# A change to a kernel

A Trainium2 kernel in raw Bass. Each change is traced through the code before it is run; then its result is given, and at the end why.

## The inputs

From the reference program:

~~~python
D_MODEL = 1024
BATCH = 1
SEQ = 256
DEPTH = 2
MEM_LEN = 256
MIX_WIDTH = D_MODEL
SSM_WIDTH = D_MODEL // 4
SSM_GROUP = 16
SSM_GROUPS = SSM_WIDTH // SSM_GROUP
SSM_STATE = 64
SSM_DT_MIN = 1e-3
SSM_DT_MAX = 1e-1
RET_HEADS = 4
RET_HEAD_DIM = D_MODEL // 16
RET_WIDTH = RET_HEADS * RET_HEAD_DIM
RET_CHUNK = 128
ROPE_BASE = 10000.0
SB_HEADS = 8
SB_HEAD_DIM = D_MODEL // 16
SB_WIDTH = SB_HEADS * SB_HEAD_DIM
SB_BLOCK = 128
IN_COLS = SSM_WIDTH + 4 * RET_WIDTH + 3 * SB_WIDTH
CROSS_HEADS = 4
CROSS_HEAD_DIM = D_MODEL // CROSS_HEADS
D_FF = ((8 * D_MODEL // 3 + 255) // 256) * 256
N_EXPERTS = 8
TOP_K = 2
N_DENSE = (DEPTH + 1) // 2
N_MOE = DEPTH // 2
NORM_EPS = 1e-6
GN_EPS = 1e-6
kernel_name = "hybrid_s5_retention_stickbreak_moe"
F32 = jnp.float32
~~~

The reference program's inputs, by name, type and shape:

~~~text
x: float32 [1, 256, 1024]
mem: float32 [1, 256, 1024]
mix_norm_w: float32 [2, 1024]
w_in: float32 [2, 1024, 2816]
ssm_lambda_re: float32 [2, 16, 64]
ssm_lambda_im: float32 [2, 16, 64]
ssm_b_re: float32 [2, 16, 64, 16]
ssm_b_im: float32 [2, 16, 64, 16]
ssm_c_re: float32 [2, 16, 16, 64]
ssm_c_im: float32 [2, 16, 16, 64]
ssm_d: float32 [2, 256]
ssm_log_dt: float32 [2, 16]
ssm_w_glu: float32 [2, 256, 256]
mix_out_gain: float32 [2, 1024]
w_out: float32 [2, 1024, 1024]
cross_norm_w: float32 [2, 1024]
mem_norm_w: float32 [1024]
w_cross_q: float32 [2, 1024, 1024]
w_cross_kv: float32 [2, 1024, 2048]
w_cross_o: float32 [2, 1024, 1024]
ffn_norm_w: float32 [2, 1024]
w_dense_gu: float32 [1, 1024, 5632]
w_dense_down: float32 [1, 2816, 1024]
w_router: float32 [1, 1024, 8]
w_expert_gu: float32 [1, 8, 1024, 5632]
w_expert_down: float32 [1, 8, 2816, 1024]
final_norm_w: float32 [1024]
~~~

## The kernel

This version passes the check below. Parts that the changes do not touch are left out, as marked.

~~~python
import math
from contextlib import ExitStack
import numpy as np
import concourse.bass as bass
from concourse import mybir
F32 = mybir.dt.float32
F32R = mybir.dt.float32r
I32 = mybir.dt.int32
ACT = mybir.ActivationFunctionType
ALU = mybir.AluOpType
AX_X = mybir.AxisListType.X
P = 128
D = 1024
S = 256
DEPTH = 2
KC = D // P
TT = S // P
EPS = 1e-6
SSM_W = 256
NT = 8
RH = 4
SH = 8
DH = 64
CH = 4
F = 2816
NJ = F // 256
NE = 8
SLOTS = 11
JOBS_E = 6 * NJ
SLOT = 1024
STAGES = 3
ROUND = 128
MASKED = -30000.0
TWO_PI_HI = 6.28125
TWO_PI_LO = 2 * math.pi - 6.28125
ROUNDER = 12582912.0
CONST = {}
_at = 0
for _name, _w in (("ident", 128), ("tri_ge", 128), ("ones", 128), ("tri_lt", 128), ("iota", 128),
                  ("group_mask", 128), ("neg_mask", 384), ("mask_bias", 384), ("decay", RH * 256),
                  ("rope_cos", 128), ("rope_sin", 128), ("first_key", 8), ("half", 128)):
    CONST[_name] = (_at, _at + _w)
    _at += _w
CONST_W = _at
ROW = {}
# ... lines 46 to 56 left out
ROWS = _at
def constants():
    c = np.zeros((P, CONST_W), np.float32)
    def put(name, a):
        c[:, CONST[name][0]:CONST[name][1]] = a.reshape(P, -1)
# ... lines 62 to 66 left out
    put("iota", np.tile(p, (P, 1)))
# ... lines 68 to 81 left out
    put("first_key", np.tile(8.0 - np.arange(8), (P, 1)))
# ... lines 83 to 86 left out
    def full(name, l, cb):
        jobs.extend([(name, l, cb, kq) for kq in range(4)])
    def swiglu(name):
        out = []
        for step in range(NJ + 2):
            if step < NJ:
                out += [(name + "_gu", step, kq) for kq in range(4)]
            if step >= 2:
                out += [(name + "_down", step - 2, k) for k in range(2)]
        return out
# ... lines 97 to 108 left out
def plan_banks():
    uses, count = {}, [0] * 8
    def use(bank, *key):
        uses[key] = (bank, count[bank])
        count[bank] += 1
    turn = [0]
    def rot(*key, among=range(8)):
        use(among[turn[0] % len(among)], *key)
        turn[0] += 1
# ... lines 118 to 149 left out
        turn[0] = 0
# ... lines 151 to 193 left out
    before = list(count)
    def expert(r):
        use(6, "xg", r, 0)
        use(7, "xg", r, 1)
        for step in range(NJ):
            use(2 + step % 2, "egu", r, step)
            use(4 + step % 2, "ehT", r, step)
        for n in range(2):
            use(n, "ey", r, n)
        for i in range(4):
            use((0, 1, 4, 5)[i], "eo", r, i)
    expert(0)
    per_expert = [count[b] - before[b] for b in range(8)]
    for b in range(8):
        count[b] = before[b] + NE * per_expert[b]
    turn[0] = 0
    for i in range(4):
        rot("scT", 1, i)
    expert(1)
    return uses, per_expert
def swiglu_order(engine, expert):
    _, blocks = plan_jobs()
    no = {k[0][7:] + str(k[1:]): n for n, k in enumerate(blocks)}
    items = [(float(i), "block", i) for i in range(JOBS_E)]
    for j in range(NJ):
        gu = no["gu" + str((j, 3))] + STAGES
        turn = no["down" + str((j - 1, 1))] if 1 <= j < NJ - 1 or (j == NJ - 1 and not expert) else \
            no["gu" + str((1, 3))] if j == 0 else no["down" + str((NJ - 3, 1))]
        turned = turn + STAGES
        if engine == "scalar":
            items.append((gu - 0.5, "silu", j))
            items.append((turned - (1.3 if j == NJ - 2 else 0.4), "hidden", j))
        else:
            items.append((gu + 0.5, "gated", j))
            items.append((turned - 0.3 if j == NJ - 2 else turned + 0.5, "hidden", j))
    return items
def expert_order(engine):
    items = swiglu_order(engine, True)
    if engine == "scalar":
        items += [(20.5, "scatter_matrix", 0), (-0.6, "gathered", 0)]
        items += [(JOBS_E + 1.5, "result", 0), (JOBS_E + 1.6, "result", 1)]
    else:
        items += [(-1.4, "tokens", 0), (-0.5, "tokens_rest", 0)]
        items += [(JOBS_E + 5.6 + 0.1 * (i % 2) + i // 2, "scattered", i) for i in range(4)]
    return items
SCALAR_DENSE, VECTOR_DENSE = swiglu_order("scalar", False), swiglu_order("vector", False)
SCALAR_EXPERT, VECTOR_EXPERT = expert_order("scalar"), expert_order("vector")
def schedule(items):
    return sorted(items, key=lambda x: x[0])
N_ROW_LOADS = 8 * DEPTH + 2
N_SSM_LOADS = 7
IN_COLS = {"u": 0, "rqk": 256, "rvg": 768, "sq": 1280, "sk": 1792, "sv": 2304}
def trunk(nc, a, out):
    jobs, expert_jobs = plan_jobs()
    job_no = {k: n for n, k in enumerate(jobs)}
    ejob_no = {k: n for n, k in enumerate(expert_jobs)}
    BASE = len(jobs)
    uses, per_expert = plan_banks()
    with ExitStack() as ctx:
        def sb(name, *shape, dt=F32):
            return ctx.enter_context(nc.sbuf_tensor(name, [P, *shape], dt))
        def sem(name):
            return ctx.enter_context(nc.semaphore(name))
        ps = ctx.enter_context(nc.psum_tensor("ps", [P, 8, 512], F32))
        split_at = -(-nc.sbuf_base // 32) * 32
        zone_b = sb("zone_b", NT, 2, S)
        ring = sb("ring", SLOTS, SLOT)
        w_hi = sb("w_hi", STAGES, SLOT, dt=F32R)
        w_lo = sb("w_lo", STAGES, SLOT, dt=F32R)
        h_hi = sb("h_hi", 2, 2, S, dt=F32R)
        h_lo = sb("h_lo", 2, 2, S, dt=F32R)
        x_hi = nc.alloc_sbuf_tensor_at("x_hi", [P, KC, S], F32R, offset=split_at)
        x_lo = nc.alloc_sbuf_tensor_at("x_lo", [P, KC, S], F32R, offset=split_at + 4 * KC * S)
        h = sb("h", TT, D)
        hs = sb("hs", TT, D)
        xT = sb("xT", KC, S)
        yT = sb("yT", KC, S)
        memT = sb("memT", KC, S)
        ckv = sb("ckv", 2, 2048)
        consts = sb("consts", CONST_W)
        rows_in = sb("rows_in", P)
        ldt = sb("ldt", DEPTH, NT)
        cols = sb("cols", P + DEPTH * NT)
        braw = sb("braw", 2, NT, 16)
        craw = sb("craw", 2, 2, 2, 64)
        wglu = sb("wglu", 2, 256)
        wrt = sb("wrt", KC, NE)
        sp = sb("sp", 20, DEPTH * NT)
        stat = sb("stat", 64)
        flag = sb("flag", 1, dt=I32)
        rot_tab = sb("rot_tab", 2, NT, S)
        zone_s = sb("zone_s", 6144)
        ptmp = sb("ptmp", 2, S)
        eps = sb("eps", 1)
        cstat = sb("cstat", 4)
        def c(name):
            return consts[:, CONST[name][0]:CONST[name][1]]
        ident, ones = c("ident"), c("ones")
        def col(name, l, i):
            r = ROW[name, l] + i
            return cols[:, r:r + 1]
        kT = ckv[:, 0, :].rearrange("p (c s) -> p c s", c=KC)
        vr = ckv[:, 1, :].rearrange("p (t d) -> p t d", t=TT)
        rqkT = ckv[:, 0, 0:1024].rearrange("p (c s) -> p c s", c=4)
        rvg = ckv[:, 0, 1024:2048].rearrange("p (t d) -> p t d", t=TT)
        rsc = ckv[:, 1, 0:768].rearrange("p (b s) -> p b s", b=2)
        ro = ckv[:, 1, 768:1280].rearrange("p (t d) -> p t d", t=TT)
        ro2 = ckv[:, 1, 1280:1792].rearrange("p (t d) -> p t d", t=TT)
        rqk = yT[:, 4:8, :].rearrange("p (t q) s -> p t (q s)", t=TT)
        rtmp = yT[:, 0:2, :].rearrange("p (x q) s -> p x (q s)", x=2)
        sqT = zone_s[:, 0:1024].rearrange("p (c s) -> p c s", c=4)
        skT = zone_s[:, 1024:2048].rearrange("p (c s) -> p c s", c=4)
        sv = zone_s[:, 2048:3072].rearrange("p (t d) -> p t d", t=TT)
        sa = zone_s[:, 3072:3840].rearrange("p (b s) -> p b s", b=2)
        slf = xT[:, 0:3, :].rearrange("p c s -> p (c s)").rearrange("p (b s) -> p b s", b=2)
        sw = xT[:, 3:6, :].rearrange("p c s -> p (c s)").rearrange("p (b s) -> p b s", b=2)
        uT = zone_s[:, 3840:4352].rearrange("p (c s) -> p c s", c=2)
        bb = zone_s[:, 4352:4864].rearrange("p (r i x) -> p r i x", r=2, i=NT)
        BT = zone_s[:, 4864:5376].rearrange("p (f r s) -> p f r s", f=2, r=2)
        CT = zone_s[:, 5376:5888].rearrange("p (f r s) -> p f r s", f=2, r=2)
        bbt = zone_s[:, 5888:6144].rearrange("p (r i x) -> p r i x", r=2, i=NT)
        yin = hs[:, 0, :].rearrange("p (r i s) -> p r i s", r=2, i=2)
        ysc = hs[:, 1, :].rearrange("p (r i s) -> p r i s", r=2, i=2)
        vtmp = yT[:, 2:4, :]
        rot_tmp = ckv[:, 1, :].rearrange("p (x i s) -> p x i s", x=2, i=NT)
        gT = zone_b[:, 0]
        glu_s = zone_b[:, 1]
        sq_a = zone_b[:, 2]
        sq_c = zone_b[:, 4:6].rearrange("p i r s -> p (i r) s")
        rstd_a = zone_b[:, 3, 0]
        rstd_c = zone_b[:, 3, 1]
        cqT = zone_b[:, 0:4].rearrange("p i r s -> p (i r) s")
        cp = zone_b[:, 4:6].rearrange("p i r s -> p i r s")
        cpT = zone_b[:, 6:8]
        sg = zone_s[:, 0:512].rearrange("p (b s) -> p b s", b=2)
        hh = zone_s[:, 512:1536].rearrange("p (b t s) -> p b t s", b=2, t=2)
        sel = rot_tab[:, 0].rearrange("p i s -> p (i s)")
        gsel = zone_b[:, 0:4].rearrange("p i r s -> p (i r s)")
        scT = rot_tab[:, 1].rearrange("p i s -> p (i s)")
        xg = zone_s[:, 2560:3584].rearrange("p (c s) -> p c s", c=KC)
        ye = zone_s[:, 3584:4608]
        sc_cur = zone_s[:, 4608:4864]
        rt = zone_s[:, 4864:5888].rearrange("p (n x) -> p n x", n=64)
        fin_w = yT[:, 0:4, :].rearrange("p c s -> p (c s)")
        sqj = yT[:, 4:8, :].rearrange("p c s -> p (c s)")
        landed = [sem(f"slot{s}_landed") for s in range(SLOTS)]
        bank_filled = [sem(f"bank{b}_filled") for b in range(8)]
        bank_free = [sem(f"bank{b}_free") for b in range(8)]
        consts_in, x_in, mem_in, rows_landed, ssm_in, router_in, finw_in, out_done = (
            sem(n) for n in ("consts_in", "x_in", "mem_in", "rows_landed", "ssm_in", "router_in", "finw_in", "out_done"))
        dve_step, act_step, pool_step = sem("dve_step"), sem("act_step"), sem("pool_step")
        names = ("eps_ready rstd_ready hs_ready sp_dt sp_range sp_sin sp_ready bb_ready rot_ready yin_im ysc_ready "
                 "x_re x_im rqk_ready rgn_sq rgn_rstd yb_ready sa_ready slf_ready sw_ready gelu_ready glu_ready sqa_ready "
                 "sqc_ready rstda rstdc ya_T yc_T cs_max cp_exp cp_ready gate_exp gate_in sel_ready gsel_ready mask_ready "
                 "flag_ready sg_ready sc_ready h_final final_ready ring_read hi_ready lo_ready stage_read xT_hi xT_lo hT_hi hT_lo xg_raw").split()
        s = {n: sem(n) for n in names}
        def bank(key):
            return ps[:, uses[key][0], :]
        def wait_filled(eng, *key, e=None):
            b, n = uses[key]
            eng.wait_ge(bank_filled[b], n + 1 if e is None else e * per_expert[b] + (n + 1))
        def wait_taken(eng, *key, e=None):
            b, n = uses[key]
            eng.wait_ge(bank_free[b], n + 1 if e is None else e * per_expert[b] + (n + 1))
        def free(ins, *key):
            ins.then_inc(bank_free[uses[key][0]], 1)
        class Chain:
            def __init__(self, eng, sem_, base=0):
                self.eng, self.sem, self.n = eng, sem_, base
            def do(self, ins):
                ins.then_inc(self.sem, 1)
                self.n += 1
                self.settle()
            def settle(self):
                self.eng.wait_ge(self.sem, self.n)
# ... lines 369 to 387 left out
        def dense_no(k):
            return job_no[k] - job_no["dense_gu", 0, 0]
        def stage_release(blocks, fill_gu, fill_down):
            out, n = [], 0
            for k in blocks:
                if k[0].endswith("_gu") and k[2] == 3:
                    out.append(fill_gu(k[1]))
                elif k[0].endswith("_down") and k[1:] == (NJ - 1, 1):
                    out.append(fill_down)
                else:
                    n += 1
                    out.append(n)
            return out, n
# ... lines 401 to 421 left out
        def slot_of(n):
            return ring[:, n % SLOTS, :]
        def start_load(sp_, n, src):
            dst = slot_of(n)
            if len(src.shape) == 4:
                dst = dst.rearrange("p (k g f) -> p k g f", k=2, g=2)
                for g in range(2):
                    sp_.dma_start(dst[:, :, g, :], src[:, :, g, :]).then_inc(landed[n % SLOTS], 16)
            else:
                if len(src.shape) == 3:
                    dst = dst.rearrange("p (k n) -> p k n", k=src.shape[1])
                sp_.dma_start(dst, src).then_inc(landed[n % SLOTS], 16)
        def parts(key):
            return 2 if key[0].endswith("_gu") else 1
# ... lines 436 to 443 left out
        def stage_free(eng, what, e=None, r=0):
            if isinstance(what, int):
                eng.wait_ge(s["stage_read"], what if e is None else e * READS + (READS * (1 + NE * r) + what))
            else:
                wait_filled(eng, *what, e=e)
        def experts(eng, order, do):
            items = schedule(order)
            def body(e, first, last):
                mine = [(at, what, j, 0) for at, what, j in items if 0 <= at < JOBS_E]
                before = [(at - JOBS_E, what, j, -1) for at, what, j in items if at >= JOBS_E and not first]
                after = [(at + JOBS_E, what, j, 1) for at, what, j in items if at < 0 and not last]
                for _, what, j, d in sorted(mine + before + after, key=lambda x: x[0]):
                    do[what](e + d, j)
                if last:
                    for at, what, j in items:
                        if at >= JOBS_E:
                            do[what](e, j)
# ... lines 461 to 466 left out
        def _(sync):
# ... lines 468 to 473 left out
            def wait_free(k):
                if k in dense_jobs:
                    sync.wait_ge(s["lo_ready"], dense_no(k) + 1)
                elif isinstance(release[k], int):
                    sync.wait_ge(s["ring_read"], release[k])
                else:
                    wait_filled(sync, *release[k])
# ... lines 481 to 483 left out
            def expert_source(i, e):
                k = expert_jobs[i]
                one = isinstance(e, int)
                if k[0] == "expert_gu":
                    w = a["w_expert_gu"][0].rearrange("e (k p) (g f) -> p e k g f", p=P, g=2)
                    kk, f = slice(2 * k[2], 2 * k[2] + 2), slice(256 * k[1], 256 * k[1] + 256)
                    return w[:, e, kk, :, f] if one else w[:, bass.ds(e, 1), kk, :, f].rearrange("p e k g f -> p (e k) g f")
                w = a["w_expert_down"][0].rearrange("e (j k p) n -> p e j k n", p=P, k=2)
                return w[:, e, k[1], k[2]] if one else w[:, bass.ds(e, 1), k[1], k[2]]
            def expert_round(r):
                def split(e, i):
                    sync.wait_ge(s["lo_ready"], e * JOBS_E + (JOBS_E * (1 + NE * r) + i + 1))
                for i in range(SLOTS):
                    if r == 0:
# ... lines 498 to 520 left out
        def _(pe):
            seen = [0] * 8
            def claim(*key, e=None, again=False):
                b, n = uses[key]
                if e is None:
                    assert seen[b] == n, key
                    seen[b] += 1
                    if n:
                        pe.wait_ge(bank_free[b], n)
                else:
                    pe.wait_ge(bank_free[b], e * per_expert[b] + n)
                return ps[:, b, :]
            def done(mm, *key):
                mm.then_inc(bank_filled[uses[key][0]], 1)
            def arrived(key):
                n = job_no[key]
                pe.wait_ge(landed[n % SLOTS], landed_at[n])
                return slot_of(n)
            def split_block(n, i):
                pe.wait_ge(s["lo_ready"], n + 1)
                return w_hi[:, i % STAGES, :], w_lo[:, i % STAGES, :]
            def product3(dst, x, x_rest, w, w_rest, first, last):
                nc.tensor.matmul(dst, x, w, start=first, stop=False, skip_group_check=True)
                nc.tensor.matmul(dst, x_rest, w, start=False, stop=False, skip_group_check=True)
                return nc.tensor.matmul(dst, x, w_rest, start=False, stop=last, skip_group_check=True)
            def transposes_of_rows(l, which, src):
                for i in range(4):
                    bk = claim("normT", l, which, i)
                    for cc in range(2):
                        for t in range(TT):
                            o = cc * 256 + t * P
                            ch = 2 * i + cc
                            mm = nc.tensor.transpose(bk[:, o:o + P], src[:, t, ch * P:(ch + 1) * P], ident)
                    done(mm, "normT", l, which, i)
            def rows_product(keys, lhs, name, l, cb, kc=KC):
                banks = [claim(*k) for k in keys]
                for kq in range(4):
# ... lines 558 to 567 left out
            def cols_product(keys, rhs, name, l, cb):
                ws = [arrived((name, l, cb, kq)).rearrange("p (k n) -> p k n", k=2) for kq in range(4)]
                for i, key in enumerate(keys):
                    bk = claim(*key)
                    for cc in range(2):
                        m = (2 * i + cc) * P
                        for kk in range(KC):
                            mm = nc.tensor.matmul(bk[:, cc * 256:cc * 256 + 256], ws[kk // 2][:, kk % 2, m:m + P],
                                                  rhs[:, kk, :], start=(kk == 0), stop=(kk == KC - 1))
                    done(mm, *key)
            def all_taken(*keys):
                for k in keys:
                    wait_taken(pe, *k)
            def xT_written(l, which):
                all_taken(*[("normT", l, which, i) for i in range(4)])
# ... lines 583 to 591 left out
            for l in range(DEPTH):
# ... lines 593 to 639 left out
                def ret_scores(hd):
                    bk = claim("rs", l, hd)
                    p0, cc = DH * (hd % 2), hd // 2
                    nc.tensor.matmul(bk[:, 0:256], rqkT[p0:p0 + DH, 2 + cc, 0:P], rqkT[p0:p0 + DH, cc, :], start=True, stop=True)
                    mm = nc.tensor.matmul(bk[:, 256:384], rqkT[p0:p0 + DH, 2 + cc, P:256], rqkT[p0:p0 + DH, cc, P:256],
                                          start=True, stop=True)
                    done(mm, "rs", l, hd)
                def ret_out(hd):
                    wait_taken(pe, "rs", l, hd)
                    sc, o = rsc[:, hd % 2], DH * hd
                    nc.tensor.matmul(ob[:, o:o + DH], sc[:, 0:P], rvg[:, 0, o:o + DH], start=True, stop=True)
                    nc.tensor.matmul(ob[:, 256 + o:256 + o + DH], sc[:, P:256], rvg[:, 0, o:o + DH], start=True, stop=False)
                    return nc.tensor.matmul(ob[:, 256 + o:256 + o + DH], sc[:, 256:384], rvg[:, 1, o:o + DH],
                                            start=False, stop=True)
# ... lines 654 to 741 left out
                def cross_scores(hd):
                    bk = claim("cs", l, hd)
                    for t in range(TT):
                        for k in range(2):
                            mm = nc.tensor.matmul(bk[:, 256 * t:256 * t + 256], cqT[:, 2 * hd + k, t * P:(t + 1) * P],
                                                  kT[:, 2 * hd + k, :], start=(k == 0), stop=(k == 1))
                    done(mm, "cs", l, hd)
# ... lines 749 to 775 left out
                if l == 0:
                    pe.wait_ge(s["xT_hi"], 1)
                    pe.wait_ge(s["xT_lo"], 1)
                    for step in range(NJ + 2):
                        if step < NJ:
# ... lines 781 to 811 left out
                        if 1 <= step <= NJ:
                            j = step - 1
                            for t in range(TT):
                                wait_taken(pe, "gu", j, t)
                                bk = claim("hT", j, t)
                                for k in range(2):
# ... lines 818 to 835 left out
            def expert_round(r):
# ... lines 837 to 846 left out
                def gather(e):
                    for i in range(2):
                        bk = claim("xg", r, i, e=e)
                        for x in range(4):
                            ch = 4 * i + x
                            for t in range(TT):
                                mm = nc.tensor.matmul(bk[:, x * P:(x + 1) * P], hs[:, t, ch * P:(ch + 1) * P],
                                                      sel[:, bass.ds(e * 256 + t * P, P)], start=(t == 0), stop=(t == 1))
                        done(mm, "xg", r, i)
                def gate_up(e, step):
                    bk = claim("egu", r, step, e=e)
                    for kq in range(4):
                        i = ejob_no["expert_gu", step, kq]
                        w, w_rest = (x.rearrange("p (k n) -> p k n", k=2) for x in split_block(e * JOBS_E + (first + i), i))
                        for k in range(2):
                            kk = 2 * kq + k
                            mm = product3(bk, x_hi[:, kk, 0:P], x_lo[:, kk, 0:P], w[:, k, :], w_rest[:, k, :],
                                          kk == 0, kk == KC - 1)
                        if kq < 3:
                            mm.then_inc(s["stage_read"], 1)
                    done(mm, "egu", r, step)
                def down(e, j):
                    for k in range(2):
# ... lines 870 to 881 left out
                        if (j, k) != (NJ - 1, 1):
                            mm.then_inc(s["stage_read"], 1)
                def turn(e, j):
                    wait_taken(pe, "egu", r, j, e=e)
                    bk = claim("ehT", r, j, e=e)
                    for k in range(2):
                        mm = nc.tensor.transpose(bk[:, k * P:(k + 1) * P], hh[:, j % 2, 0, k * P:(k + 1) * P], ident)
                    done(mm, "ehT", r, j)
                def scatter(e):
                    for n in range(2):
                        wait_taken(pe, "ey", r, n, e=e)
                    pe.wait_ge(s["sc_ready"], e + (1 + r * NE))
                    for i in range(4):
                        t, n = i // 2, i % 2
                        bk = claim("eo", r, i, e=e)
                        mm = nc.tensor.matmul(bk, sc_cur[:, t * P:(t + 1) * P], ye[:, 512 * n:512 * n + 512],
                                              start=True, stop=True)
                        done(mm, "eo", r, i)
                def gathered(e):
                    pe.wait_ge(s["xT_hi"], e + (2 + r * NE))
                    pe.wait_ge(s["xT_lo"], e + (2 + r * NE))
                def expert(e, last):
                    for step in range(1, NJ):
# ... lines 905 to 931 left out
        def _(act):
# ... lines 933 to 946 left out
            def load_ssm(l):
                for r, n in enumerate(("ssm_b_re", "ssm_b_im")):
                    act.dma_start(braw[:, r], a[n][l].rearrange("(i g) n x -> (g n) i x", g=2)).then_inc(ssm_in, 16)
                for r, n in enumerate(("ssm_c_re", "ssm_c_im")):
                    w = a[n][l].rearrange("(f g) x n -> (g x) f n", f=2)
                    for dup in range(2):
                        act.dma_start(craw[:, :, r, dup, :], w).then_inc(ssm_in, 16)
                act.dma_start(wglu[:, :, :], a["ssm_w_glu"][l].rearrange("(k p) n -> p k n", p=P)).then_inc(ssm_in, 16)
# ... lines 955 to 957 left out
            def row_norm(src, after=None, l=None):
# ... lines 959 to 972 left out
                ch.settle()
                nc.scalar.activation(stat[:, o:o + 2], stat[:, o + 2:o + 4], ACT.Exp, scale=-0.5).then_inc(s["rstd_ready"], 1)
            act.wait_ge(s["eps_ready"], 1)
            act.wait_ge(mem_in, 32)
            row_norm(memT.rearrange("p (t c) s -> p t (c s)", t=TT))
            wait_taken(act, "cols")
            nc.scalar.activation(sp[:, 1, :], cols[:, P:P + DEPTH * NT], ACT.Exp).then_inc(s["sp_dt"], 1)
            act.wait_ge(x_in, 16)
            row_norm(h)
# ... lines 982 to 987 left out
            for l in range(DEPTH):
                if l:
                    row_norm(h, "down")
                def evacuate(key, dst, scale=None):
                    wait_filled(act, *key)
                    if scale is None:
                        free(nc.scalar.copy(dst, bank(key)), *key)
                    else:
                        free(nc.scalar.mul(dst, bank(key), scale), *key)
                def two(dst, i):
                    return dst[:, 2 * i:2 * i + 2, :].rearrange("p c s -> p (c s)")
                evacuate(("u", l), uT.rearrange("p c s -> p (c s)"))
                for i in range(NT):
                    evacuate(("bu", l, i), zone_b[:, i].rearrange("p r s -> p (r s)"))
                for name, dst, sc in (("sq", sqT, DH ** -0.5), ("sk", skT, None)):
                    for i in range(2):
                        evacuate((name, l, i), two(dst, i), sc)
                for t in range(TT):
                    wait_filled(act, "rvg", l, t)
                    ch.do(nc.scalar.copy(rvg[:, t, 0:256], bank(("rvg", l, t))[:, 0:256]))
                    ch.settle()
                    free(nc.scalar.activation(rvg[:, t, 256:512], bank(("rvg", l, t))[:, 256:512], ACT.Silu), "rvg", l, t)
                for t in range(TT):
                    evacuate(("sv", l, t), sv[:, t, :])
                for w_ in range(2):
                    evacuate(("rT", l, w_), two(rqkT, w_))
                act.wait_ge(s["rgn_sq"], l + 1)
                ch.do(nc.scalar.activation(stat[:, 40:48], stat[:, 32:40], ACT.Ln, bias=eps[:, 0:1], scale=1.0 / DH))
                ch.settle()
                nc.scalar.activation(stat[:, 48:56], stat[:, 40:48], ACT.Exp, scale=-0.5).then_inc(s["rgn_rstd"], 1)
                for step in range(SH + 1):
                    if step < SH:
# ... lines 1020 to 1063 left out
                for hd in range(CH):
# ... lines 1065 to 1070 left out
                    ch.settle()
                    nc.scalar.copy(stat[:, 63:64], stat[:, 61:62]).then_inc(s["cp_exp"], 1)
                    evacuate(("cp", l, hd), cpT[:, hd % 2].rearrange("p m s -> p (m s)"))
                row_norm(h, "o", l)
                if l == 0:
# ... lines 1076 to 1078 left out
                    def silu(j):
                        for t in range(TT):
                            wait_filled(act, "gu", j, t)
                            nc.scalar.activation(sg[:, t], bank(("gu", j, t))[:, 0:256], ACT.Silu).then_inc(s["sg_ready"], 1)
                    def hidden(j):
                        for t in range(TT):
                            wait_filled(act, "hT", j, t)
                            nc.scalar.copy(h_hi[:, j % 2, :, t * P:(t + 1) * P],
                                           bank(("hT", j, t))[:, 0:256].rearrange("p (k s) -> p k s", k=2)).then_inc(s["hT_hi"], 1)
                    def hi_block(i):
                        n = job_no[dense_jobs[i]]
                        act.wait_ge(landed[n % SLOTS], landed_at[n])
                        if i >= STAGES:
                            stage_free(act, dense_stage[i - STAGES])
                        nc.scalar.copy(w_hi[:, i % STAGES, :], slot_of(n)).then_inc(s["hi_ready"], 1)
                    for _, what, j in schedule(SCALAR_DENSE):
                        {"block": hi_block, "silu": silu, "hidden": hidden}[what](j)
            act.wait_ge(s["gate_in"], 1)
            nc.scalar.activation(rt[:, 2, 0:2], rt[:, 1, 0:2], ACT.Exp).then_inc(s["gate_exp"], 1)
            def expert_round(r):
# ... lines 1099 to 1104 left out
                def silu(e, j):
                    wait_filled(act, "egu", r, j, e=e)
                    nc.scalar.activation(sg[:, j % 2], bank(("egu", r, j))[:, 0:256], ACT.Silu).then_inc(s["sg_ready"], 1)
                def hidden(e, j):
                    wait_filled(act, "ehT", r, j, e=e)
                    nc.scalar.copy(h_hi[:, j % 2, :, 0:P],
                                   bank(("ehT", r, j))[:, 0:256].rearrange("p (k s) -> p k s", k=2)).then_inc(s["hT_hi"], 1)
                def hi_block(e, i):
                    sl = (BASE + i) % SLOTS
                    act.wait_ge(landed[sl], e * e_total[sl] + (e_landed[i] + r * NE * e_total[sl]))
                    stage_free(act, stage[(i - STAGES) % JOBS_E], e if i >= STAGES else e - 1, r)
                    nc.scalar.copy(w_hi[:, i % STAGES, :], slot_of(BASE + i)).then_inc(s["hi_ready"], 1)
                def scatter_matrix(e, _):
                    b, n = uses["eo", r, 3]
                    act.wait_ge(bank_filled[b], e * per_expert[b] + (n + 1 - per_expert[b]))
                    nc.scalar.copy(sc_cur, scT[:, bass.ds(e * 256, 256)]).then_inc(s["sc_ready"], 1)
                def result(e, n_):
                    wait_filled(act, "ey", r, n_, e=e)
                    free(nc.scalar.copy(ye[:, 512 * n_:512 * n_ + 512], bank(("ey", r, n_))), "ey", r, n_)
                def gathered(e, _):
                    act.wait_ge(s["xg_raw"], e * 2 + (2 + 2 * NE * r))
                    nc.scalar.copy(x_hi[:, :, 0:P], xg).then_inc(s["xT_hi"], 1)
                do = {"block": hi_block, "silu": silu, "hidden": hidden, "scatter_matrix": scatter_matrix,
                      "result": result, "gathered": gathered}
# ... lines 1129 to 1133 left out
            with act.If(more):
                expert_round(1)
            act.dma_start(fin_w, a["final_norm_w"].rearrange("(o d) -> o d", o=1).to_broadcast([P, D])).then_inc(finw_in, 16)
            act.wait_ge(s["h_final"], 1)
            row_norm(h)
        @block.vector
        def _(dve):
            ch = Chain(dve, dve_step)
            v = nc.vector
            def tt(out_, x, y, op):
                ch.do(v.tensor_tensor(out_, x, y, op))
# ... lines 1145 to 1147 left out
            def scale_rows(src):
                n = norm_no[0]
                norm_no[0] += 1
                dve.wait_ge(s["rstd_ready"], n + 1)
                for t in range(TT):
                    ins = v.tensor_scalar(hs[:, t, :], src[:, t, :], stat[:, 4 * n + t:4 * n + t + 1], None, ALU.mult)
                    if t == TT - 1:
                        ins.then_inc(s["hs_ready"], 1)
                    else:
                        ch.do(ins)
                ch.settle()
            def scaled_transposes(l, which, dst, weight, wl):
                for i in range(4):
                    wait_filled(dve, "normT", l, which, i)
                    w = cols[:, ROW[weight, wl] + 2 * i:ROW[weight, wl] + 2 * i + 2]
                    free(v.tensor_tensor(dst[:, 2 * i:2 * i + 2, :], bank(("normT", l, which, i)).rearrange("p (c s) -> p c s", c=2),
                                         w.rearrange("p (c o) -> p c o", o=1).to_broadcast([P, 2, 256]), ALU.mult), "normT", l, which, i)
# ... lines 1165 to 1172 left out
            def spv(i):
                return sp[:, i, :].rearrange("p (l i) -> p l i", l=2)
# ... lines 1175 to 1215 left out
            def add_to_h(keys):
                for key, t, n in keys:
                    wait_filled(dve, *key)
                    hv = h[:, t, 512 * n:512 * n + 512]
                    free(v.tensor_tensor(hv, hv, bank(key), ALU.add), *key)
                for key, t, n in keys:
                    wait_taken(dve, *key)
            for l in range(DEPTH):
# ... lines 1224 to 1258 left out
                free(v.scalar_tensor_tensor(out=CT[:, :, 1, :], in0=cb4[:, :, 1, :], scalar=-1.0, in1=gm, op0=ALU.mult, op1=ALU.mult), "CT", l)
                dve.wait_ge(s["rot_ready"], l + 1)
                for g in range(4):
                    wait_taken(dve, "bu", l, 2 * g)
# ... lines 1263 to 1301 left out
                def wide(x):
                    return x.rearrange("p (g o) -> p g o", o=1).to_broadcast([P, 8, DH])
# ... lines 1304 to 1351 left out
                ch.settle()
                v.tensor_copy(stat[:, 60:61], stat[:, 62:63]).then_inc(s["ya_T"], 1)
                dve.wait_ge(s["rstdc"], l + 1)
                for cc in range(4):
                    ch.do(v.scalar_tensor_tensor(out=yT[:, 4 + cc, :], in0=yT[:, 4 + cc, :], scalar=col("gain", l, 4 + cc), in1=rstd_c,
                                                 op0=ALU.mult, op1=ALU.mult))
                ch.settle()
                v.tensor_copy(stat[:, 60:61], stat[:, 62:63]).then_inc(s["yc_T"], 1)
                add_to_h([(("out", l, n, t), t, n) for n in range(2) for t in range(TT)])
                scale_rows(h)
                scaled_transposes(l, "cross", xT, "cross_norm", l)
                def head_out(hd):
                    wait_filled(dve, "co", l, hd)
                    free(v.tensor_copy(yT[:, 2 * hd:2 * hd + 2, :].rearrange("p c s -> p (c s)"), bank(("co", l, hd))), "co", l, hd)
                for hd in range(CH):
                    wait_filled(dve, "cs", l, hd)
                    ch.do(v.tensor_reduce(cstat[:, 0:2], bank(("cs", l, hd)).rearrange("p (t s) -> p t s", t=2), AX_X, ALU.max))
                    ch.settle()
                    v.tensor_scalar(stat[:, 56:58], cstat[:, 0:2], -1.0, None, ALU.mult).then_inc(s["cs_max"], 1)
                    dve.wait_ge(s["cp_exp"], CH * l + hd + 1)
                    free(v.reciprocal(cstat[:, 2:4], stat[:, 58:60]), "cs", l, hd)
# ... lines 1373 to 1386 left out
                if l == 0:
                    dve.wait_ge(s["xT_hi"], 1)
                    v.tensor_tensor(x_lo[:, :, :], xT[:, :, :], x_hi[:, :, :].bitcast(F32), ALU.subtract).then_inc(s["xT_lo"], 1)
                    def gated(j):
                        for t in range(TT):
                            dve.wait_ge(s["sg_ready"], 2 * j + t + 1)
                            if j >= 2:
                                wait_filled(dve, "hT", j - 2, t)
                            free(v.tensor_tensor(hh[:, j % 2, t, :], sg[:, t], bank(("gu", j, t))[:, 256:512], ALU.mult), "gu", j, t)
                    def hidden(j):
                        for t in range(TT):
                            dve.wait_ge(s["hT_hi"], 2 * j + t + 1)
                            ts = slice(t * P, (t + 1) * P)
                            v.tensor_tensor(h_lo[:, j % 2, :, ts], bank(("hT", j, t))[:, 0:256].rearrange("p (k s) -> p k s", k=2),
                                            h_hi[:, j % 2, :, ts].bitcast(F32), ALU.subtract).then_inc(s["hT_lo"], 1)
                            dve.wait_ge(s["hT_lo"], 2 * j + t + 1)
                            free(v.tensor_copy(stat[:, 60:61], stat[:, 62:63]), "hT", j, t)
                    def lo_block(i):
                        dve.wait_ge(s["hi_ready"], i + 1)
                        v.tensor_tensor(w_lo[:, i % STAGES, :], slot_of(job_no[dense_jobs[i]]), w_hi[:, i % STAGES, :].bitcast(F32),
                                        ALU.subtract).then_inc(s["lo_ready"], 1)
                    for _, what, j in schedule(VECTOR_DENSE):
                        {"block": lo_block, "gated": gated, "hidden": hidden}[what](j)
                    add_to_h([(("down", 2 * t + n), t, n) for t in range(TT) for n in range(2)])
            def r3(i):
                return rt[:, i, :].rearrange("p (t e) -> p t e", t=2)
            def over_e(x):
                return x.rearrange("p (t o) -> p t o", o=1).to_broadcast([P, 2, NE])
            MASK, DIFF, EXPD, LOG, EQ, KEY, OH1, OH2, GATE, SLOTN, MX, CNT = range(12)
            key8 = c("first_key").rearrange("p (o e) -> p o e", o=1).to_broadcast([P, 2, NE])
            wait_filled(dve, "logits")
            free(v.tensor_copy(rt[:, LOG, :], bank(("logits",))[:, 0:16]), "logits")
            wait_taken(dve, "logits")
            for k, oh in enumerate((OH1, OH2)):
# ... lines 1421 to 1456 left out
            def expert_round(r):
# ... lines 1458 to 1461 left out
                def spread(x):
                    return x.rearrange("p (t e o) -> p e t o", t=2, o=1).to_broadcast([P, NE, 2, P])
# ... lines 1464 to 1467 left out
                dve.wait_ge(s["sel_ready"], r + 1)
                v.tensor_tensor(gsel4, sel4, spread(rt[:, GATE, :]), ALU.mult).then_inc(s["gsel_ready"], 1)
                fw = cols[:, ROW["ffn_norm", 1]:ROW["ffn_norm", 1] + 8].rearrange("p (c o) -> p c o", o=1)
                def tokens(e, _):
                    for i in range(2):
                        wait_filled(dve, "xg", r, i, e=e)
                        v.tensor_tensor(xg[:, 4 * i:4 * i + 4, :], bank(("xg", r, i)).rearrange("p (c s) -> p c s", c=4),
                                        fw[:, 4 * i:4 * i + 4].to_broadcast([P, 4, P]), ALU.mult).then_inc(s["xg_raw"], 1)
                def tokens_rest(e, _):
                    dve.wait_ge(s["xT_hi"], e + (2 + NE * r))
                    for i in range(2):
                        dve.wait_ge(s["xg_raw"], e * 2 + (2 + 2 * NE * r))
                        free(v.tensor_copy(stat[:, 60 + i:61 + i], stat[:, 62:63]), "xg", r, i)
                    v.tensor_tensor(x_lo[:, :, 0:P], xg, x_hi[:, :, 0:P].bitcast(F32), ALU.subtract).then_inc(s["xT_lo"], 1)
                def gated(e, j):
                    dve.wait_ge(s["sg_ready"], e * NJ + (2 * NJ + j + 1 + r * NE * NJ))
                    if j >= 2:
                        wait_filled(dve, "ehT", r, j - 2, e=e)
                    free(v.tensor_tensor(hh[:, j % 2, 0, :], sg[:, j % 2], bank(("egu", r, j))[:, 256:512], ALU.mult), "egu", r, j)
                def hidden(e, j):
                    n = e * NJ + (2 * NJ + j + 1 + r * NE * NJ)
                    dve.wait_ge(s["hT_hi"], n)
                    v.tensor_tensor(h_lo[:, j % 2, :, 0:P], bank(("ehT", r, j))[:, 0:256].rearrange("p (k s) -> p k s", k=2),
                                    h_hi[:, j % 2, :, 0:P].bitcast(F32), ALU.subtract).then_inc(s["hT_lo"], 1)
                    dve.wait_ge(s["hT_lo"], n)
                    free(v.tensor_copy(stat[:, 60:61], stat[:, 62:63]), "ehT", r, j)
                def lo_block(e, i):
                    dve.wait_ge(s["hi_ready"], e * JOBS_E + (JOBS_E * (1 + NE * r) + i + 1))
                    v.tensor_tensor(w_lo[:, i % STAGES, :], slot_of(BASE + i), w_hi[:, i % STAGES, :].bitcast(F32),
                                    ALU.subtract).then_inc(s["lo_ready"], 1)
                def scattered(e, i):
                    wait_filled(dve, "eo", r, i, e=e)
                    hv = h[:, i // 2, 512 * (i % 2):512 * (i % 2) + 512]
                    free(v.tensor_tensor(hv, hv, bank(("eo", r, i)), ALU.add), "eo", r, i)
                do = {"block": lo_block, "gated": gated, "hidden": hidden, "tokens": tokens, "tokens_rest": tokens_rest,
                      "scattered": scattered}
# ... lines 1504 to 1509 left out
            with dve.If(more):
                expert_round(1)
            v.tensor_copy(stat[:, 60:61], stat[:, 62:63]).then_inc(s["h_final"], 1)
            n = norm_no[0]
            dve.wait_ge(s["rstd_ready"], n + 1)
# ... lines 1515 to 1519 left out
        def _(pool):
            ch = Chain(pool, pool_step)
            g_ = nc.gpsimd
            def tt(out_, x, y, op):
                ch.do(g_.tensor_tensor(out_, x, y, op))
            pool.wait_ge(s["sp_ready"], 1)
            for l in range(DEPTH):
                pool.wait_ge(ssm_in, 16 * N_SSM_LOADS * (l + 1))
                if l:
                    wait_filled(pool, "gu", 0, 0)
                ch.do(g_.memset(bb[:, :, :, :], 0.0))
                ch.settle()
                for q in range(2):
                    p0 = 64 * q
                    rows = slice(p0, p0 + 64)
                    def z(i):
                        return sp[rows, i, 8 * l:8 * l + 8].rearrange("p (i o) -> p i o", o=1).to_broadcast([64, NT, 16])
                    br, bi = braw[rows, 0], braw[rows, 1]
                    for r, (x, y, op) in enumerate(((br, bi, ALU.subtract), (bi, br, ALU.add))):
# ... lines 1539 to 1542 left out
                        if q and r:
                            ins.then_inc(s["bb_ready"], 1)
                        else:
                            ch.do(ins)
                            ch.settle()
                pool.wait_ge(s["bb_ready"], l + 1)
                re, im = rot_tab[:, 0], rot_tab[:, 1]
                ch.do(g_.memset(re[:, :, 0:1], 1.0))
                ch.do(g_.memset(im[:, :, 0:1], 0.0))
                ch.do(g_.tensor_copy(re[:, :, 1:2], sp[:, 12, 8 * l:8 * l + 8].rearrange("p (i o) -> p i o", o=1)))
                ch.do(g_.tensor_copy(im[:, :, 1:2], sp[:, 5, 8 * l:8 * l + 8].rearrange("p (i o) -> p i o", o=1)))
                ch.settle()
                m = 1
                while m < S:
                    n = min(m, S - 1 - m)
                    if n <= 0:
                        break
                    w_ = [P, NT, n]
                    lo, hi, top = slice(1, n + 1), slice(m + 1, m + n + 1), slice(m, m + 1)
                    t1 = rot_tmp[:, 0, :, 0:n]
                    t2 = rot_tmp[:, 1, :, 0:n]
                    mr, mi = re[:, :, top].to_broadcast(w_), im[:, :, top].to_broadcast(w_)
                    tt(t1, re[:, :, lo], mr, ALU.mult)
                    tt(t2, im[:, :, lo], mi, ALU.mult)
                    ch.settle()
                    tt(re[:, :, hi], t1, t2, ALU.subtract)
                    ch.settle()
                    tt(t1, re[:, :, lo], mi, ALU.mult)
                    tt(t2, im[:, :, lo], mr, ALU.mult)
                    ch.settle()
                    tt(im[:, :, hi], t1, t2, ALU.add)
                    ch.settle()
                    m *= 2
                g_.memset(ptmp[:, 0, 0:1], 0.0).then_inc(s["rot_ready"], 1)
                pool.wait_ge(s["rot_ready"], l + 1)
                for g in range(4):
                    wait_taken(pool, "bu", l, 2 * g)
# ... lines 1580 to 1596 left out
_INS = ["x", "mem", "mix_norm_w", "w_in", "ssm_lambda_re", "ssm_lambda_im", "ssm_b_re", "ssm_b_im", "ssm_c_re", "ssm_c_im",
        "ssm_d", "ssm_log_dt", "ssm_w_glu", "mix_out_gain", "w_out", "cross_norm_w", "mem_norm_w", "w_cross_q", "w_cross_kv",
        "w_cross_o", "ffn_norm_w", "w_dense_gu", "w_dense_down", "w_router", "w_expert_gu", "w_expert_down", "final_norm_w"]
def kernel(**inputs):
# ... lines 1601 to 1606 left out
    for name, v in host.items():
        arrays[f"in_{name}"] = v
        args[name] = nc.dram_tensor(f"in_{name}", v.shape, mybir.dt.from_np(v.dtype), kind="ExternalInput").ap()
    out = nc.dram_tensor("out_0", (1, S, D), F32, kind="ExternalOutput").ap()
# ... lines 1611 to 1614 left out
~~~

## The check

Each version is built for the chip and then run in the instruction-level simulator with its race detector on. The run must end, and the outputs must be finite and agree with the reference within bounds. A version can fail by a data race, a semaphore race, a deadlock, NaN or inf, wrong values, a read of memory that it has not written, or a refusal by the build. The simulator fills memory that was never written with NaN and refuses most reads of bytes that still belong to an earlier tile.

## Change 1, to the kernel above

~~~diff
--- before.py
+++ after.py
@@ -28,7 +28,8 @@
 SLOTS = 11
 JOBS_E = 6 * NJ
 SLOT = 1024
-STAGES = 3
+STAGES = 6
+LAG = 4
 ROUND = 128
 MASKED = -30000.0
 TWO_PI_HI = 6.28125
@@ -216,25 +217,25 @@
     no = {k[0][7:] + str(k[1:]): n for n, k in enumerate(blocks)}
     items = [(float(i), "block", i) for i in range(JOBS_E)]
     for j in range(NJ):
-        gu = no["gu" + str((j, 3))] + STAGES
+        gu = no["gu" + str((j, 3))] + LAG
         turn = no["down" + str((j - 1, 1))] if 1 <= j < NJ - 1 or (j == NJ - 1 and not expert) else \
             no["gu" + str((1, 3))] if j == 0 else no["down" + str((NJ - 3, 1))]
-        turned = turn + STAGES
+        turned = turn + LAG
         if engine == "scalar":
             items.append((gu - 0.5, "silu", j))
             items.append((turned - (1.3 if j == NJ - 2 else 0.4), "hidden", j))
         else:
             items.append((gu + 0.5, "gated", j))
-            items.append((turned - 0.3 if j == NJ - 2 else turned + 0.5, "hidden", j))
+            items.append((turned - 0.6 if j == NJ - 2 else turned + 0.5, "hidden", j))
     return items
 def expert_order(engine):
     items = swiglu_order(engine, True)
     if engine == "scalar":
         items += [(20.5, "scatter_matrix", 0), (-0.6, "gathered", 0)]
-        items += [(JOBS_E + 1.5, "result", 0), (JOBS_E + 1.6, "result", 1)]
+        items += [(JOBS_E + LAG - 1.5, "result", 0), (JOBS_E + LAG - 1.4, "result", 1)]
     else:
         items += [(-1.4, "tokens", 0), (-0.5, "tokens_rest", 0)]
-        items += [(JOBS_E + 5.6 + 0.1 * (i % 2) + i // 2, "scattered", i) for i in range(4)]
+        items += [(JOBS_E + LAG + 2.6 + 0.1 * (i % 2) + i // 2, "scattered", i) for i in range(4)]
     return items
 SCALAR_DENSE, VECTOR_DENSE = swiglu_order("scalar", False), swiglu_order("vector", False)
 SCALAR_EXPERT, VECTOR_EXPERT = expert_order("scalar"), expert_order("vector")
@@ -255,21 +256,27 @@
         def sem(name):
             return ctx.enter_context(nc.semaphore(name))
         ps = ctx.enter_context(nc.psum_tensor("ps", [P, 8, 512], F32))
-        split_at = -(-nc.sbuf_base // 32) * 32
+        def place():
+            return -(-nc.sbuf_base // 32) * 32
+        split_at = place()
         zone_b = sb("zone_b", NT, 2, S)
         ring = sb("ring", SLOTS, SLOT)
-        w_hi = sb("w_hi", STAGES, SLOT, dt=F32R)
-        w_lo = sb("w_lo", STAGES, SLOT, dt=F32R)
         h_hi = sb("h_hi", 2, 2, S, dt=F32R)
         h_lo = sb("h_lo", 2, 2, S, dt=F32R)
         x_hi = nc.alloc_sbuf_tensor_at("x_hi", [P, KC, S], F32R, offset=split_at)
         x_lo = nc.alloc_sbuf_tensor_at("x_lo", [P, KC, S], F32R, offset=split_at + 4 * KC * S)
         h = sb("h", TT, D)
         hs = sb("hs", TT, D)
+        yT_at = place()
+        yT = sb("yT", KC, S)
         xT = sb("xT", KC, S)
-        yT = sb("yT", KC, S)
+        sb("w_lo_end", STAGES * SLOT - 2 * KC * S)
         memT = sb("memT", KC, S)
+        ckv_at = place()
         ckv = sb("ckv", 2, 2048)
+        sb("w_hi_end", STAGES * SLOT - 2 * 2048)
+        w_hi = nc.alloc_sbuf_tensor_at("w_hi", [P, STAGES, SLOT], F32R, offset=ckv_at)
+        w_lo = nc.alloc_sbuf_tensor_at("w_lo", [P, STAGES, SLOT], F32R, offset=yT_at)
         consts = sb("consts", CONST_W)
         rows_in = sb("rows_in", P)
         ldt = sb("ldt", DEPTH, NT)
@@ -315,7 +322,7 @@
         yin = hs[:, 0, :].rearrange("p (r i s) -> p r i s", r=2, i=2)
         ysc = hs[:, 1, :].rearrange("p (r i s) -> p r i s", r=2, i=2)
         vtmp = yT[:, 2:4, :]
-        rot_tmp = ckv[:, 1, :].rearrange("p (x i s) -> p x i s", x=2, i=NT)
+        rot_tmps = [x.rearrange("p (x i s) -> p x i s", x=2, i=NT) for x in (ckv[:, 1, :], zone_s[:, 1536:3584])]
         gT = zone_b[:, 0]
         glu_s = zone_b[:, 1]
         sq_a = zone_b[:, 2]
@@ -334,8 +341,8 @@
         ye = zone_s[:, 3584:4608]
         sc_cur = zone_s[:, 4608:4864]
         rt = zone_s[:, 4864:5888].rearrange("p (n x) -> p n x", n=64)
-        fin_w = yT[:, 0:4, :].rearrange("p c s -> p (c s)")
-        sqj = yT[:, 4:8, :].rearrange("p c s -> p (c s)")
+        fin_w = zone_s[:, 1536:2560]
+        sqj = zone_s[:, 0:1024]
         landed = [sem(f"slot{s}_landed") for s in range(SLOTS)]
         bank_filled = [sem(f"bank{b}_filled") for b in range(8)]
         bank_free = [sem(f"bank{b}_free") for b in range(8)]
@@ -999,6 +1006,8 @@
                 evacuate(("u", l), uT.rearrange("p c s -> p (c s)"))
                 for i in range(NT):
                     evacuate(("bu", l, i), zone_b[:, i].rearrange("p r s -> p (r s)"))
+                if l:
+                    act.wait_ge(s["rot_ready"], l + 1)
                 for name, dst, sc in (("sq", sqT, DH ** -0.5), ("sk", skT, None)):
                     for i in range(2):
                         evacuate((name, l, i), two(dst, i), sc)
@@ -1405,6 +1414,7 @@
                         dve.wait_ge(s["hi_ready"], i + 1)
                         v.tensor_tensor(w_lo[:, i % STAGES, :], slot_of(job_no[dense_jobs[i]]), w_hi[:, i % STAGES, :].bitcast(F32),
                                         ALU.subtract).then_inc(s["lo_ready"], 1)
+                    dve.wait_ge(s["xT_lo"], 1)
                     for _, what, j in schedule(VECTOR_DENSE):
                         {"block": lo_block, "gated": gated, "hidden": hidden}[what](j)
                     add_to_h([(("down", 2 * t + n), t, n) for t in range(TT) for n in range(2)])
@@ -1477,7 +1487,7 @@
                     dve.wait_ge(s["xT_hi"], e + (2 + NE * r))
                     for i in range(2):
                         dve.wait_ge(s["xg_raw"], e * 2 + (2 + 2 * NE * r))
-                        free(v.tensor_copy(stat[:, 60 + i:61 + i], stat[:, 62:63]), "xg", r, i)
+                        free(v.tensor_copy(stat[:, 56 + i:57 + i], stat[:, 62:63]), "xg", r, i)
                     v.tensor_tensor(x_lo[:, :, 0:P], xg, x_hi[:, :, 0:P].bitcast(F32), ALU.subtract).then_inc(s["xT_lo"], 1)
                 def gated(e, j):
                     dve.wait_ge(s["sg_ready"], e * NJ + (2 * NJ + j + 1 + r * NE * NJ))
@@ -1559,8 +1569,8 @@
                         break
                     w_ = [P, NT, n]
                     lo, hi, top = slice(1, n + 1), slice(m + 1, m + n + 1), slice(m, m + 1)
-                    t1 = rot_tmp[:, 0, :, 0:n]
-                    t2 = rot_tmp[:, 1, :, 0:n]
+                    t1 = rot_tmps[l][:, 0, :, 0:n]
+                    t2 = rot_tmps[l][:, 1, :, 0:n]
                     mr, mi = re[:, :, top].to_broadcast(w_), im[:, :, top].to_broadcast(w_)
                     tt(t1, re[:, :, lo], mr, ALU.mult)
                     tt(t2, im[:, :, lo], mi, ALU.mult)
~~~

### Trace

1. The diff, hunk by hunk.
- `STAGES` 3 to 6, new `LAG = 4`: sizes of `w_hi`, `w_lo`, the index `i % STAGES`, `stage_free`.
- `swiglu_order`, `expert_order`: positions of silu, gated, hidden, result, scattered.
- Allocation: `w_lo` aliases `yT`, `xT`, `w_lo_end`; `w_hi` aliases `ckv`, `w_hi_end`.
- `rot_tmps`: layer 0 in `ckv[:, 1]`, layer 1 in `zone_s[:, 1536:3584]`.
- `fin_w` to `zone_s[:, 1536:2560]`, `sqj` to `zone_s[:, 0:1024]`.
- ACT waits `rot_ready >= 2` in layer 1.
- DVE waits `xT_lo >= 1` before the dense blocks.
- `tokens_rest` dummy writes move to `stat[:, 56:58]`.
- POOL uses `rot_tmps[l]`.

2. Space. Removed: 2 × 3 × 1024 × 4 = 24576 bytes. Added: `w_lo_end` 6144 − 4096 = 2048 words, `w_hi_end` the same, 16384 bytes together. The total falls by 8192 bytes. `yT` + `xT` + pad = 6144 words = 6 stages; `ckv` + pad likewise. All sizes are multiples of 32 bytes, so the aliases line up: `w_lo` stages 0,1 on `yT`, 2,3 on `xT`, 4,5 on the pad; `w_hi` stages 0 to 3 on `ckv`.

3. Operand types under the aliases. `w_hi`, `w_lo` are `F32R` and are read by `product3`. Under their own names they are written only by `hi_block` and `lo_block`, each before `split_block` passes `lo_ready`. The same bytes are written as `F32` under `yT`, `xT`, `ckv`, by compute engines in the printed lines. Whether the builder tracks rounding by name or by address, the Trainium skill does not say. `sqj` lies over `sg` and `hh`, all `F32`.

4. Stage index across experts. `JOBS_E` = 66, 66 % 6 = 0, so `i % STAGES` continues across experts. `hi_block(e, 0)` waits on `stage[60]` of expert e − 1, which used stage 0. For e = 0 the value is `-READS + READS*(1+NE*r) + what`, for r = 0 the dense layer's count when `what` is an integer. Job order: gu0 = 0..3, gu1 = 4..7, gu j starts at 6j − 4, down j at 6j + 12 for j ≤ 8. gu10 = 56..59, down8 = 60,61, down9 = 62,63, down10 = 64,65. Jobs 60..64 are integer releases. Job 65 is `fill_down`, a bank wait with e − 1, met now by i = 5 and before by i = 2; `stage` itself is built in lines left out.

5. Does `w_lo` overwrite `xT` or `yT` while still read, dense layer? `lo_block(2)` writes `xT[:, 0:4]`. Readers: the ACT copy into `x_hi` (signals `xT_hi`, left out) and the DVE subtract into `x_lo`. DVE waits `xT_hi >= 1` before the subtract, and the new `dve.wait_ge(s["xT_lo"], 1)` holds all blocks until the subtract completes. `yT` is last read by the "o" matmuls; `add_to_h` waits on those banks before DVE reaches the dense section. Both are ordered.

6. `w_hi` over `ckv`, dense layer. ACT runs `row_norm(h, "o", l)` before `hi_block(0)`. The "o" banks fill after the `cs` and `co` matmuls that read `kT`, `vr`; the Trainium skill's PSUM page states that matmuls start and complete in program order. The wait inside `row_norm` is left out. Going back, layer 1 writes `rvg`, `rqkT` after `row_norm(h, "down")`, and the "down" banks fill after the last read of `w_hi`.

7. Back from `w_lo` to `xT`, `yT` in layer 1. The last `lo_block` completes before PE's last `split_block`, the down banks fill after it, and `add_to_h` waits on them. `scaled_transposes` follows. DVE's `vtmp` use comes after `wait_taken(dve, "bu", l, ...)`, later still.

8. Expert rounds. `hi_block(0, 0)` follows `gate_in` on ACT, which follows "logits" on DVE and so the cross attention on PE. `lo_block(0, 2)` overwrites `xT`, read by the logits matmul; DVE has passed `wait_filled(dve, "logits")`. In layer 1 `xT` has no split copy in the printed lines, since `x_hi` comes from `xg`.

9. `rot_tmps[1]`, words 1536..3584. POOL begins layer 1 at `wait_filled(pool, "gu", 0, 0)`, during the dense layer, when `w_hi` occupies `ckv`; the move avoids that. In the dense layer `sg` is 0..512 and `hh` 512..1536, disjoint. Earlier tenants `skT` upper half and `sv` of layer 0 were read by attention matmuls, and `sa` by DVE, before gu fills. Later writers: `skT`, `sv`, `sa` on ACT, all after the new `rot_ready >= 2`. `rot_ready` increments follow `ch.settle()`. `uT` at 3840 is outside. Any DVE write of `sa` follows `dve.wait_ge(s["rot_ready"], l + 1)`. POOL reaches that increment without needing layer-1 evacuations, so no cycle forms. The shape 2048 = 2 × 8 × 128 holds n ≤ 127.

10. `sqj` over `sqT`, `sg`, `hh`. It serves as `row_norm` scratch, whose lines are left out. Calls in the printed lines: mem and x norms at the start, before `sqT` is written; "o" after attention; "down" after dense work; final after `h_final`. After the "o" norm, DVE writes `hh` following `sg_ready`, an ACT completion later than the norm's settle. After the first norm `sqT` is written on ACT following `ch.settle()`. The final norm follows `h_final`, with the last `eo` bank ordering the `hh` reads.

11. `fin_w`. The DMA from ACT writes 1536..2560 after the experts. Last users were `skT`, `sv` of layer 1; `xg` starts at 2560, `hh` ends at 1536. ACT has waited on many later banks.

12. Deadlock in the new order, ACT. Block i needs job i − 6 read. silu j sits at last-gu + 3.5; blocks before it need jobs up to last-gu − 3, so no cycle. hidden0 at 10.6, hidden1 at 16.6 (down0 = 12,13). hidden j + 2 rewrites `h_hi[j % 2]`; it waits on `hT` filled, which PE issues after down j. hidden9 at 62.7; hidden10 at 64.6 (expert) or 66.6 (dense). Order by j holds, and blocks 61..64 need jobs 55..58 only.

13. DVE. gated j at last-gu + 4.5: gated0 7.5, gated1 11.5, gated2 15.5, gated10 63.5. hidden9 moves to 63.4, ahead of gated10, as the −0.6 intends. PE's turn j needs gated j; blocks ahead of it need ACT blocks up to last-gu + 4, which need jobs up to last-gu − 2, and silu j just before block last-gu + 4. silu j + 1 overwriting `sg` in the dense layer: silu1 at 10.5 waits on gu1 filled. gated0 at 7.5 follows lo block 7, which PE needs for gu1, so `lo_ready >= 8` does not cover gated0. With `STAGES = 3` gated0 sat at 6.5, before block 7.

14. Following that. Dense `sg[:, t]` has no `j % 2`. gated0 reads it on DVE. silu1 rewrites it after `wait_filled(act, "gu", 1, t)`. PE's path to that fill: `lo_ready >= 8`, incremented by block 7, issued before gated0; the bank claim covers j − 2 or an earlier use; `wait_taken(pe, "gu", 0, t)` comes in the turn, after gu of step 1 (`1 <= step <= NJ` block follows the `step < NJ` block). ACT before silu1: blocks 8, 9, 10 wait on jobs 2, 3, 4, none behind gated0; hidden0 is at 10.6, after silu1. If "gu" j reuses the same bank pair each step the claim would order it, but then turn and hT would stall; those `plan_banks` lines are left out. For j = 2, PE's turn 0 and lo block 11 precede gu2's fill, yet gated1 sits at 11.5, after block 11, and turn 1 follows step 2's gu... silu2 at 14.5 again is unordered against gated1. From j = 3, gu3 ends at 17, after gated2 at 15.5, but closer spacing of four jobs in gu0, gu1, gu2 leaves the first two pairs open.

15. Forecast. Space, aliases and order close, apart from builder handling of the aliases. The first certain fault is ACT's silu1 write of `sg[:, t]` against DVE's gated0 read in the dense layer, with no printed wait between them. The race detector should report a data race.

Verdict before the run: it fails with a data race (chance of passing: 17 in 100).

### Result

The version passed the check.

## Why change 1 passed

A near version failed with a data race:

~~~text
RaceCondition: Single-core race (core 0)
WRITE(stat) without proper synchronization with prior op WRITE(stat) which is DVE instruction #615, but this WRITE is only synchronized with DVE instructions through #614.
Prior Instruction I-12280 : DVE TensorCopy wait:S[hT_lo]>=33 out=[dt.float32@stat_set+60:[[64, 128], [1, 1]]] in=[dt.float32@stat_set+62:[[64, 128], [1, 1]]]  update:S[bank4_free]++1
Current Instruction I-12283 : DVE TensorCopy wait:S[xg_raw]>=4 out=[dt.float32@stat_set+60:[[64, 128], [1, 1]]] in=[dt.float32@stat_set+62:[[64, 128], [1, 1]]]  update:S[bank6_free]++1
~~~

From that version to this one:

~~~diff
--- before.py
+++ after.py
@@ -1488,5 +1488,5 @@
                     for i in range(2):
                         dve.wait_ge(s["xg_raw"], e * 2 + (2 + 2 * NE * r))
-                        free(v.tensor_copy(stat[:, 60 + i:61 + i], stat[:, 62:63]), "xg", r, i)
+                        free(v.tensor_copy(stat[:, 56 + i:57 + i], stat[:, 62:63]), "xg", r, i)
                     v.tensor_tensor(x_lo[:, :, 0:P], xg, x_hi[:, :, 0:P].bitcast(F32), ALU.subtract).then_inc(s["xT_lo"], 1)
                 def gated(e, j):
~~~

The most fragile place was the DVE dummy copy that only carries a `free`. With `LAG = 4`, expert `hidden` j = 10 sits at 61 + 4 + 0.5 = 65.5, and the next expert's `tokens_rest` at −0.5 + 66 = 65.5. The stable sort of `mine + before + after` puts `hidden` directly in front.

The message fits this pair. I-12280 waits `hT_lo>=33` (22 + 10 + 1) and frees bank 4: `hidden(0, 10)`. I-12283 waits `xg_raw>=4` and frees bank 6: `tokens_rest(1)`, i = 0. Both write `stat[:, 60:61]`. `xg_raw` is raised by `tokens` at 64.6, before `hidden`, so the wait does not cover that write. In the original kernel `hidden` sat at 64.5, ahead of `tokens`, and the same wait covered it.

`stat[:, 56 + i:57 + i]` removes the overlap. In the printed lines those columns were last used by cross attention, and successive `tokens_rest` writes are separated by a fresh `xg_raw` wait.

The rule comes from the message: two writes to the same bytes on DVE need a wait or an explicit drain that covers the earlier one. The Trainium skill's "VectorE: DVE Perf Modes" measures only the read-after-write case. Chip behaviour of this pair is not run.

The trace in hindsight. Step 15 called the `sg` pair "The first certain fault", although the "gu" bank plan and PE's dense gate-and-up lines are left out. Step 14 dismissed its own closer with "but then turn and hT would stall", which is false: `gated(j)` waits only on `sg_ready` and "hT" j − 2, never on turn j. Four "down" banks plus two "gu" and two "hT" make 8, so "gu" likely keeps one bank per t, and `claim` waits for `gated`'s `free`. The passing version has these lines and no race was reported.

No step after 1 visited the `stat` hunk or placed DVE `hidden` 10 at 65.5, beside `tokens_rest`.

Two numbers were wrong. In step 12, hidden9 is 65 − 1.3 = 63.7, not 62.7. In step 13 it is 65 − 0.6 = 64.4, not 63.4, so it follows gated10 at 63.5.

To carry over. When a change shifts positions in a hand-sorted engine schedule, recompute the order, ties included, and check each pair that shares scratch bytes, adjacent or not, for a wait or an explicit drain that covers the earlier write. Before calling a reused buffer a race, test whether the PSUM bank's `claim` and `free` already order it.
